# A change to a kernel

A Trainium2 kernel in raw Bass. Each change is traced through the code before it is run; then its result is given, and at the end why.

## The inputs

From the reference program:

~~~python
D_MODEL = 1024
BATCH = 1
SEQ = 2048
DEPTH = 1
CTX_LEN = 256
GRID_W = 64
W_LRU = D_MODEL // 2
W_POOL = D_MODEL // 4
W_CONF = D_MODEL // 4
W_MIX = W_LRU + W_POOL + W_CONF
LRU_HEADS = 8
LRU_HD = W_LRU // LRU_HEADS
LRU_CONV = 4
LRU_C = 8.0
POOL_WINDOWS = (2, 4, 8, 16)
POOL_GROUPS = len(POOL_WINDOWS)
POOL_GD = W_POOL // POOL_GROUPS
CONF_K = 31
IN_WIDTHS = (W_LRU, W_LRU, W_POOL, W_POOL, W_CONF, W_CONF, W_CONF)
N_IN = sum(IN_WIDTHS)
IN_SPLITS = tuple(int(v) for v in np.cumsum(IN_WIDTHS)[:-1])
EPS = 1e-6
LN_EPS = 1e-5
kernel_name = "hybrid_lru_pool_conformer_dit"
~~~

The reference program's inputs, by name, type and shape:

~~~text
x: float32 [1, 2048, 1024]
c: float32 [1, 1024]
ctx: float32 [1, 256, 1024]
c_ctx: float32 [1024]
w_mod: float32 [1, 1024, 3072]
b_mod: float32 [1, 3072]
g_pre: float32 [1, 1024]
w_in: float32 [1, 1024, 2304]
lru_conv_w: float32 [1, 4, 512]
lru_conv_b: float32 [1, 512]
lru_wa: float32 [1, 2, 8, 64, 64]
lru_ba: float32 [1, 2, 512]
lru_wx: float32 [1, 2, 8, 64, 64]
lru_bx: float32 [1, 2, 512]
lru_lambda: float32 [1, 2, 512]
pool_w: float32 [1, 4, 64, 64]
pool_scale: float32 [1, 256]
conf_dw: float32 [1, 31, 256]
conf_dw_b: float32 [1, 256]
conf_ln_g: float32 [1, 256]
conf_ln_b: float32 [1, 256]
conf_pw: float32 [1, 256, 256]
w_out: float32 [1, 1024, 1024]
g_post: float32 [1, 1024]
~~~

## The kernel

This version passes the check below. Parts that the changes do not touch are left out, as marked.

~~~python
import concourse.bass as bass
from concourse import mybir
from contextlib import ExitStack
P = 128
D = 1024
SEQ = 2048
CTX = 256
KD = D // P
CH = 512
NCH = SEQ // CH
TPC = CH // P
NT_IN = 18
V_LRU, G_LRU, V_POOL, G_POOL, V_CONF, GG_CONF, G_CONF = 0, 4, 8, 10, 12, 14, 16
N_LRU = 4
CONF_K = 31
HALO = CONF_K // 2
PHASES = 8
NPH = SEQ // PHASES
# ... lines 19 to 22 left out
PH = 8
# ... lines 24 to 36 left out
N_CU = N_LRU
CONV_FROM = 20
Z_SLOTS = 3
U_SLOTS = 2
def unit_list():
    units, convs = [], 0
    for n, (o, c) in enumerate(PROJECTIONS):
# ... lines 44 to 48 left out
UNITS = unit_list()
CONV_AT = [UNITS.index(("conv", g)) for g in range(N_CONV)]
PROJ_AT = [UNITS.index(u) for u in PROJECTIONS]
CONV_TILES = (V_CONF, V_CONF + 1, GG_CONF, GG_CONF + 1)
def unit_of(tile, chunk):
    return N_CU + UNITS.index((ORDER.index(tile), chunk))
# ... lines 55 to 58 left out
GATES_AFTER = [PROJ_AT[8 + 23 * q // 10] for q in range(STEPS)]
STEP_END = GATES_AFTER[1:] + [GATES_AFTER[-1] + 1]
WIDE = range(N_CU + 2 * NCH, N_CU + GATES_AFTER[-1] + 1)
PU_BANK = [(0, 1, 6, 7)[U % 4] if U in WIDE else U % 2 for U in range(N_CU + len(UNITS))]
# ... lines 63 to 72 left out
def mixer_kernel(nc, x, ctx, par, w_mod, b_gate, g_post, w_in, gate_w, pool_w, conv_dw, conf_pw, w_out,
# ... lines 74 to 79 left out
    with es:
# ... lines 81 to 97 left out
        xTh = fixed.take("xTh", [P, KD, SEQ], f32r)
        xTl = fixed.take("xTl", [P, KD, SEQ], f32r)
# ... lines 100 to 105 left out
        gacc = fixed.take("gacc", [P, D])
        onesk = fixed.take("onesk", [P, P])
# ... lines 108 to 160 left out
        py = a4.take("py", [P, CH])
# ... lines 162 to 170 left out
        def wo_hi(k):
            return xTh[:, k, 0:HALF]
        def wo_lo(k):
            return xTl[:, k, 0:HALF]
        def wo_raw(k):
            return xg[:, k, 0:HALF]
        def z_cols(c):
            return slice(HALF + c % 2 * CH, HALF + c % 2 * CH + CH)
        a6 = Area(r0, end)
        xres = a6.take("xres", [P, 2, D])
        tout = a6.take("tout", [P, 2, D])
        sqj = a6.take("sqj", [P, D])
        gbc = a6.take("gbc", [P, D])
        gpo = a6.take("gpo", [P, D])
        posr2 = a6.take("posr2", [P, 2, CH])
        posc2 = a6.take("posc2", [P, CH])
        def col(i, n=1):
            return sml[:, i:i + n]
        cs = col(0, 16)
        mo = 16
        kn, kp, k2 = col(48, 8), col(56, 8), col(64, 8)
        epsc, lnepsc = col(72), col(73)
        sq2 = col(74, 8)
        ssq = col(82, 4)
        rst = col(86, 8)
        carry = col(94, 2)
        lt = col(96, 32)
        ss2, ssum, rs2, rr2 = lt[:, 0:2], lt[:, 2:3], lt[:, 3:4], lt[:, 4:5]
        def par_col(name, i=0, n=1):
            return prm[:, PAR[name] + i:PAR[name] + i + n]
        bank = [es.enter_context(nc.psum_tensor(f"bank{i}", [P, CH], f32)) for i in range(8)]
        pu = [bank[b] for b in PU_BANK]
        gr = bank[2:4]
        gi_ = bank[4:6]
# ... lines 205 to 212 stand in the diff
        s_wm = [sem(f"wmod_in{m}") for m in range(8)]
        s_mrow, s_modT = sem("mod_rows"), sem("mod_turned")
        s_cs, s_mod, s_sc, s_kl = sem("silu_c"), sem("mod_psum"), sem("scales_ready"), sem("lru_consts")
        s_xin = [sem(f"x_in{g}") for g in range(NCH + 1)]
        s_pr, s_pad, s_pcd = sem("posrow_in"), sem("posrow_added"), sem("poscol_added")
        s_sqh, s_ssum, s_el = sem("squares_half"), sem("square_sums"), sem("exp_lam")
        s_oss = sem("out_square_sum")
        s_sq, s_sd, s_xh = sem("squares"), sem("rms_root"), sem("xhat_ready")
        s_tp, s_f, s_hh, s_hl = sem("transposed"), sem("modulated"), sem("hT_hi"), sem("hT_lo")
        s_wr, s_whi, s_wlo = [sem(f"w_raw_in{b}") for b in range(2)], sem("w_hi"), sem("w_lo")
        s_pu, s_ev = sem("unit_done"), sem("unit_evacuated")
        s_us = [sem(f"u_stored{b}") for b in range(U_SLOTS)]
        s_gz, s_gw, s_gwh, s_gwl = sem("gatew_zeroed"), sem("gatew_in"), sem("gatew_hi"), sem("gatew_lo")
        s_v, s_cv = [sem(f"v_in{b}") for b in range(2)], sem("convolved")
        s_sh, s_sl, s_pg, s_sig = sem("split_hi"), sem("split_lo"), sem("gates_done"), sem("sigmoids")
        s_aq, s_exp, s_m2, s_rt = sem("a_and_q"), sem("tanhs"), sem("one_minus_a2"), sem("roots")
        s_ix, s_st, s_ya, s_ys = sem("gated_input"), sem("scan_done"), sem("y_added"), sem("y_stored")
        s_czero, s_cgs, s_cz = sem("conf_zeroed"), sem("conf_sigmoid"), sem("conf_glu")
        s_czh, s_czl = sem("conf_z_hi"), sem("conf_z_lo")
        s_cl = [sem(f"conf_in{b}") for b in range(Z_SLOTS)]
        s_cwr, s_cwhi, s_cwlo = [sem(f"convw_in{b}") for b in range(2)], sem("convw_hi"), sem("convw_lo")
        s_dve = sem("dve_chain")
        s_pool = sem("pool_chain")
        s_tw, s_twz, s_twh, s_twl = sem("tailw_in"), sem("tailw_zero"), sem("tailw_hi"), sem("tailw_lo")
        s_ones = sem("ones_ready")
        s_la, s_mu, s_zc, s_lsq, s_var = sem("ln_in"), sem("ln_mean"), sem("ln_centred"), sem("ln_squares"), sem("ln_var")
        s_lsd, s_lzn, s_lsi, s_lhi, s_llo = sem("ln_root"), sem("ln_normed"), sem("ln_silu"), sem("ln_hi"), sem("ln_lo")
        s_lpw, s_lye, s_lys = sem("conf_product"), sem("conf_y"), sem("conf_y_stored")
        s_pa = sem("pair_sums")
# ... lines 242 to 248 stand in the diff
        s_om, s_osq, s_ort, s_ot = sem("out_product"), sem("out_squares"), sem("out_root"), sem("out_weighted")
        s_xr = [sem(f"xres_in{b}") for b in range(2)]
        s_xp, s_of = sem("xres_pos"), sem("out_final")
        s_out = [sem(f"out_stored{b}") for b in range(2)]
        s_p2c = sem("poscol2_in")
        block = es.enter_context(nc.Block())
        GROUPS = [("ctx", CTX // P)] + [(c, TPC) for c in range(NCH)]
        def tiles_before(g):
            return 0 if g == 0 else CTX // P + TPC * (g - 1)
        def group_cols(g):
            return (c3, c3 + CTX) if g == 0 else ((g - 1) * CH, g * CH)
        def rows(g, i, k0, k1):
            if g == 0:
                return cbuf[:, i, k0:k1, :]
            a = (g - 1) * CH + i * P
            return xg[:, k0:k1, a:a + P]
        def phases(ap, n):
            return ap.rearrange("p (j n) -> p j n", n=n)
        def by_phase(ap):
            return ap.rearrange("p (n j) -> p j n", j=PHASES)
        def low_place(g, k):
            return hcl[:, k, :] if g == 0 else xTl[:, k, (g - 1) * CH:g * CH]
        def slices(ap):
            return ap.rearrange("p (k j) -> p k j", j=P)
        def early_w(t):
            if t < 2:
                return wh[:, t], wl[:, t]
            a = c3 + CTX + (t - 2) * P
            return xTh[:, :, a:a + P], ewl[:, t - 2]
        W_JOBS = [(t, early_w(t)) for t in range(4)] + [(ORDER[o], (wh[:, o % 2], wl[:, o % 2])) for o in range(2, NT_IN)]
        def w_raw(w):
            return ewraw[:, w - 2] if w in (2, 3) else wraw[:, w % 2]
        LAST_OF = [max(n for n, (oo, c) in enumerate(UNITS) if oo == o) for o in range(NT_IN)]
        def w_slot_free(w):
            if w < 4:
                return 0
            return N_CU + LAST_OF[w - 4] + 1
        def w_split_at(w):
            last = LAST_OF[w - 4]
            return last + 2 if last + 2 <= GATES_AFTER[-1] else last + 1
        def w_job_of(o):
            return o if o < 2 else o + 2
        def step_chunks(s):
            return (None, None) if s == 0 else (s - 1, NCH - s)
        def xc_piece(c):
            return xc[:, 0:CTX] if c is None or c == "ctx" else xc[:, CTX + c * CH:CTX + (c + 1) * CH]
        LN_JOBS = list(range(NCH))
        POOL_JOBS = [(i, c) for c in range(NCH) for i in (0, 1)]
        rest = [("unit", n) for n in range(GATES_AFTER[-1] + 1, len(UNITS))]
        TAIL = [rest.pop(0) for _ in range(2)]
        for c in range(NCH + 1):
            now, after = c < NCH, c > 0
            TAIL += [("mu", c)] if now else []
            TAIL += [("swish", c - 1), ("pmm", 2 * c - 1)] if after else []
            TAIL.append(rest.pop(0))
            TAIL += [("pool", 2 * c)] if now else []
            TAIL.append(rest.pop(0))
            TAIL += [("var", c)] if now else []
# ... lines 307 to 327 stand in the diff
            sp.dma_start(prm[:], par).then_inc(s_par, 16)
            def load_rows(g):
                src = ctx if g == 0 else x[(g - 1) * CH:g * CH, :]
                for i in range(GROUPS[g][1]):
                    sp.dma_start(rows(g, i, 0, KD), src[i * P:(i + 1) * P, :].rearrange("p (k j) -> p k j", j=P)).then_inc(s_xin[g], 16)
            def load_pos(g):
                if g >= 2:
                    sp.wait_ge(s_pad, TPC * (g - 1))
                sp.dma_start(posr[:], pos_row[g - 1]).then_inc(s_pr, 16)
            def load_w(w):
                if w >= 2:
                    sp.wait_ge(s_wlo, w - 1)
                if w_slot_free(w):
                    sp.wait_ge(s_pu, w_slot_free(w))
                sp.dma_start(w_raw(w), w_in[W_JOBS[w][0]]).then_inc(s_wr[w % 2], 16)
            def store_out(n):
                sp.wait_ge(s_of, n + 1)
                if n + 1 < len(TILES):
                    sp.dma_start(out[n * P:(n + 1) * P, :], tout[:, n % 2, :]).then_inc(s_out[n % 2], 16)
                    return
                for h in range(2):
                    hs = slice(h * CH, (h + 1) * CH)
                    sp.wait_ge(s_of, n + 1 + h)
                    sp.dma_start(out[n * P:(n + 1) * P, hs], tout[:, n % 2, hs]).then_inc(s_out[n % 2], 16)
            for m in range(8):
                sp.dma_start(wm[:, m], w_mod[m]).then_inc(s_wm[m], 16)
                if m == 0:
                    load_w(0)
# ... lines 356 to 370 left out
            def store_u(U):
                sp.wait_ge(s_ev, U + 1)
                o, c = UNITS[U - N_CU] if U >= N_CU else (None, None)
                if U < N_CU:
# ... lines 375 to 383 left out
            def load_conv_w(j):
                if j >= 2:
                    sp.wait_ge(s_pu, N_CU + CONV_AT[j - 2] + 1)
                sp.dma_start(cwraw[:, j % 2], conv_dw[j]).then_inc(s_cwr[j % 2], 16)
            def load_conv_z(j):
                if j < Z_SLOTS:
                    sp.wait_ge(s_czero, 2)
                else:
                    sp.wait_ge(s_pu, N_CU + CONV_AT[j - Z_SLOTS] + 1)
                half, rows_ = divmod(j, P // GROUP_CH)
                for tile, dst in ((V_CONF + half, cz), (GG_CONF + half, cg)):
                    for c in range(NCH):
                        U = unit_of(tile, c)
# ... lines 397 to 406 left out
            def behind_store(n):
                for m in range(KD):
                    if n == GATE_PIECE_AT[m]:
                        if m:
                            sp.wait_ge(s_ga, m)
# ... lines 412 to 415 left out
            for U in range(N_CU):
                store_u(U)
            for n in range(GATES_AFTER[-1] + 1):
                if n == 0:
                    load_pos(4)
                behind_unit(n)
                store_u(N_CU + n)
                behind_store(n)
            def load_item(n):
                c, k = ITEMS[n]
                gt = (G_LRU + k) if k < 4 else (G_POOL + k - 4) if k < 6 else (G_CONF + k - 6)
                if n >= 3:
                    sp.wait_ge(s_zl, n - 2)
                elif n == 0:
                    sp.wait_ge(s_ys, 64 * N_LRU)
                if k == 4:
                    sp.wait_ge(s_pys, 32 * (c + 1))
                if k == 6:
                    sp.wait_ge(s_lys, 32 * (c + 1))
                U = unit_of(gt, c)
                sp.wait_ge(s_us[U % U_SLOTS], 16 * (U // U_SLOTS + 1))
                sp.dma_start(yb[:, n % 3, :], y_dram[k, :, c * CH:(c + 1) * CH]).then_inc(s_yg[n % 3], 16)
                sp.dma_start(gb[:, n % 3, :], u_dram[gt, :, c * CH:(c + 1) * CH]).then_inc(s_yg[n % 3], 16)
            def load_wo(k):
                if k == 0:
                    sp.wait_ge(s_pu, N_CU + HALF_DONE + 1)
                sp.dma_start(wo_raw(k), w_out[k * P:(k + 1) * P, :]).then_inc(s_wor[k], 16)
            for kind, n in TAIL:
                if kind == "item" and n + 3 < KD:
                    load_item(n + 3)
                if kind == "unit":
                    behind_unit(n)
# ... lines 448 to 457 stand in the diff
                    sp.dma_start(y_dram[4 + i, :, c * CH:(c + 1) * CH], pyo[:]).then_inc(s_pys, 16)
                if kind == "pw":
                    sp.wait_ge(s_lye, 2 * n + 2)
                    for i in range(2):
                        sp.dma_start(y_dram[6 + i, :, n * CH:(n + 1) * CH], ly[:, i, :]).then_inc(s_lys, 16)
            sp.wait_ge(s_lye, 2 * NCH)
            sp.wait_ge(s_lys, 32 * NCH)
            sp.wait_ge(s_pys, 32 * NCH)
            sp.dma_start(gbc[:], b_gate.partition_broadcast(P)).then_inc(s_gpo, 16)
            sp.dma_start(gpo[:], g_post.partition_broadcast(P)).then_inc(s_gpo, 16)
            sp.dma_start(posc2[:], pos_col).then_inc(s_p2c, 16)
            for kind, n in STAGE5:
                if kind == "item":
                    load_item(n)
                else:
                    if n >= 2:
                        sp.wait_ge(s_of, n - 1)
                    sp.dma_start(xres[:, n % 2, :], x[n * P:(n + 1) * P, :]).then_inc(s_xr[n % 2], 16)
                    sp.dma_start(posr2[:, n % 2, :], pos_row[n // TPC, :, n % TPC, :]).then_inc(s_xr[n % 2], 16)
                    if n >= 1:
                        store_out(n - 1)
            store_out(len(TILES) - 1)
            for b in range(2):
                sp.wait_ge(s_out[b], 16 * (len(TILES) // 2 + b))
        @block.gpsimd
        def _(pool):
            g = nc.gpsimd
            def round_hi(dst, src):
                return g.tensor_scalar(dst, src, 1.0, 1.0, ALU.mult, ALU.mult)
            g.memset(onesk[:], 1.0 / 256.0).then_inc(s_ones, 1)
# ... lines 488 to 497 left out
            def hi_group(gi, ks=range(KD)):
                a, b = group_cols(gi)
                for k in ks:
                    idx = 8 * gi + k
                    pool.wait_ge(s_f, idx + 1)
                    if gi == NCH and k == 0:
                        pool.wait_ge(s_pu, N_CU)
                    round_hi(xTh[:, k, a:b], fbuf[:, idx % 4, 0:b - a]).then_inc(s_hh, 1)
# ... lines 506 to 526 left out
            def load_v(p):
# ... lines 528 to 534 left out
                else:
                    a, b = max(c * CH - 2, 0), min((c + 1) * CH + 1, SEQ)
                    U = unit_of(V_LRU + t, NCH - 1)
# ... lines 538 to 541 left out
            def gate_w_hi(t):
# ... lines 543 to 547 left out
                for i, h in enumerate((slice(0, 64), slice(64, 128))):
                    round_hi(gwh[h, :, h], gwr[h]).then_inc(s_gwh, 1)
                    pool.wait_ge(s_gwh, 2 * t + i + 1)
            def split(q):
# ... lines 552 to 557 left out
                for d, c in enumerate(pieces):
                    round_hi(sph[:, d, 0:n], xc_piece(c)).then_inc(s_sh, 1)
                for d, c in enumerate(pieces):
# ... lines 561 to 563 left out
            def gated_input(q):
# ... lines 565 to 567 left out
                for d, c in enumerate((f, b)):
                    pool.wait_ge(s_sig, 4 * q + d + 3)
                    I = Ib[:, d, 0:n]
                    g.tensor_tensor(out=I, in0=I, in1=xc_piece(c), op=ALU.mult).then_inc(s_ix, 1)
            def add_y(q):
# ... lines 573 to 575 left out
                for d, c in enumerate(step_chunks(s)):
# ... lines 577 to 582 left out
            def conv_z_hi(j):
                pool.wait_ge(s_cz, j + 1)
                mid = slice(REACH, REACH + NPH)
                round_hi(czh[:, j % Z_SLOTS, mid], cz[:, j % Z_SLOTS, mid]).then_inc(s_czh, 1)
            W2 = CH + 2 * PH
            def load_pool(n):
# ... lines 589 to 591 left out
                U = unit_of(V_POOL + i, NCH - 1)
# ... lines 593 to 601 left out
            def load_ln(n):
                if n:
                    pool.wait_ge(s_zc, 2 * n)
                else:
                    for U in range(N_CU + CONV_AT[-1] + 1 - U_SLOTS, N_CU + CONV_AT[-1] + 1):
                        pool.wait_ge(s_us[U % U_SLOTS], 16 * (U // U_SLOTS + 1))
                part = slice(n * CH // PHASES, (n + 1) * CH // PHASES)
# ... lines 609 to 647 left out
            def pool_sums(n):
                pool.wait_ge(s_pool, zero_waits(n))
                pool.wait_ge(s_pvi, 16 * (n + 1))
                if n == 0:
                    pool.wait_ge(s_pu, N_CU + CONV_AT[-1] + 1)
                h = slice(64, 128)
# ... lines 654 to 668 left out
            def z_hi(n):
                c, k = ITEMS[n]
                pool.wait_ge(s_z, n + 1)
                if k == 0 and c < 2:
                    pool.wait_ge(s_pu, N_CU + (THREE_DONE if c == 0 else len(UNITS) - 1) + 1)
                if c >= 2 and k == 0:
                    pool.wait_ge(s_om, TPC * (c - 1))
                round_hi(xTh[:, k, z_cols(c)], yb[:, n % 3, :]).then_inc(s_zh, 1)
# ... lines 677 to 688 left out
            for kind, n in TAIL:
# ... lines 690 to 701 left out
                if kind == "item":
                    z_hi(n)
            for kind, n in STAGE5:
                if kind == "item":
# ... lines 706 to 715 left out
        def _(act):
# ... lines 717 to 729 left out
            def squares(gi):
                for i in range(GROUPS[gi][1]):
# ... lines 732 to 743 left out
                    for h, done in ((0, s_sqh), (1, s_sq)):
                        a.activation(slices(junk[h][:]), rows(gi, i, 4 * h, 4 * h + 4), ACT.Square,
# ... lines 746 to 761 left out
            def evac(U):
# ... lines 763 to 765 left out
                o, c = UNITS[U - N_CU] if U >= N_CU else (None, None)
                if U < N_CU:
                    ins = a.activation(ustage[:, U % U_SLOTS, 0:CTX], pu[U][:, 0:CTX], ACT.Copy)
                elif o == "conv":
                    ins = a.activation(ustage[:, U % U_SLOTS, 0:NPH], pu[U][:, 0:NPH], ACT.Identity,
                                       bias=par_col("conf_dw_b", c))
                elif ORDER[o] in CONV_TILES:
                    ins = a.activation(phases(ustage[:, U % U_SLOTS, :], CH // PHASES), by_phase(pu[U][:]), ACT.Copy)
                else:
                    ins = a.activation(ustage[:, U % U_SLOTS, :], pu[U][:], ACT.Copy)
                ins.then_inc(s_ev, 1)
# ... lines 777 to 811 left out
            def conv_w_hi(j):
                act.wait_ge(s_cwr[j % 2], 16 * (j // 2 + 1))
                if j >= 2:
                    act.wait_ge(s_pu, N_CU + CONV_AT[j - 2] + 1)
# ... lines 816 to 835 left out
            for gi in range(1, NCH + 1):
# ... lines 837 to 841 left out
                evac(N_CU + 2 * gi - 2)
# ... lines 843 to 846 left out
                evac(N_CU + 2 * gi - 1)
            def unit_side(n):
# ... lines 849 to 854 left out
                evac(N_CU + n)
# ... lines 856 to 869 left out
            def pool_evac(m):
# ... lines 871 to 874 left out
                a.activation(pyo[:], pmb[m % 2][:], ACT.Copy, scale=par_col("pool_scale", i)).then_inc(s_pye, 1)
            def ln_squares(m):
                for i in range(2):
# ... lines 878 to 880 left out
                    a.activation(lq[:, i, :], lr[:, m % 2, i, :], ACT.Square).then_inc(s_lsq, 1)
# ... lines 882 to 899 left out
            def out_weights_hi(k):
                act.wait_ge(s_wor[k], 16)
                if k == 0:
                    act.wait_ge(s_pu, N_CU + HALF_DONE + 1)
                a.activation(wo_hi(k), wo_raw(k), ACT.Copy).then_inc(s_woh, 1)
            def gate_silu(m):
                act.wait_ge(s_yg[m % 3], 32 * (m // 3 + 1))
                a.activation(gb[:, m % 3, :], gb[:, m % 3, :], ACT.Silu).then_inc(s_sg, 1)
            for kind, m in TAIL:
                if kind == "unit":
                    unit_side(m)
                if kind == "mu":
                    ln_squares(m)
                if kind == "var":
                    ln_root(m)
                if kind == "swish":
                    ln_swish(m)
                if kind == "wo":
                    out_weights_hi(m)
                if kind == "item":
                    gate_silu(m)
                if kind == "pmm":
                    pool_evac(m)
                if kind == "pw":
                    conf_evac(m)
            for kind, m in STAGE5:
                if kind == "item":
                    gate_silu(m)
                else:
                    if m:
                        act.wait_ge(s_oss, m)
# ... lines 931 to 937 stand in the diff
        @block.vector
        def _(dve):
            v = nc.vector
            chain = [0]
            def link(ins):
                chain[0] += 1
                ins.then_inc(s_dve, 1)
                dve.wait_ge(s_dve, chain[0])
            def stt(out, in0, sc, in1, op0, op1):
                return v.scalar_tensor_tensor(out=out, in0=in0, scalar=sc, in1=in1, op0=op0, op1=op1)
            v.memset(epsc, EPS).then_inc(s_kl, 1)
            v.memset(lnepsc, LN_EPS).then_inc(s_kl, 1)
            dve.wait_ge(s_el, 2)
            e, y, y2, sr = lt[:, 8:16], lt[:, 0:8], lt[:, 16:24], lt[:, 24:32]
            link(v.tensor_scalar(y2, e, 2.0, None, ALU.add))
            link(v.reciprocal(y2, y2))
            link(v.tensor_tensor(out=y, in0=e, in1=y2, op=ALU.mult))
            link(v.tensor_tensor(out=y2, in0=y, in1=y, op=ALU.mult))
            link(v.tensor_scalar(sr, y2, 1.0 / 21.0, 1.0 / 19.0, ALU.mult, ALU.add))
            for j in range(17, 0, -2):
                link(v.tensor_tensor(out=sr, in0=sr, in1=y2, op=ALU.mult))
                link(v.tensor_scalar(sr, sr, 1.0 / j, None, ALU.add))
            link(v.tensor_tensor(out=sr, in0=sr, in1=y, op=ALU.mult))
            link(v.tensor_scalar(y, par_col("lam", 0, 8), -1.0, 0.0, ALU.mult, ALU.max))
            link(stt(sr, sr, 2.0, y, ALU.mult, ALU.add))
            link(v.tensor_scalar(kp, sr, 8.0, None, ALU.mult))
            link(v.tensor_scalar(k2, sr, -16.0, None, ALU.mult))
            v.tensor_scalar(kn, sr, -8.0, None, ALU.mult).then_inc(s_kl, 1)
# ... lines 966 to 975 left out
            def normalise(gi):
# ... lines 977 to 980 left out
                link(v.reciprocal(rst[:, 4:4 + n], rst[:, 0:n]))
                for i in range(n):
                    r = rows(gi, i, 0, KD)
                    ins = v.tensor_scalar(r, r, rst[:, 4 + i:5 + i], None, ALU.mult)
                ins.then_inc(s_xh, 1)
            def lo_group(gi, ks=range(KD)):
                a, b = group_cols(gi)
                for k in ks:
                    idx = 8 * gi + k
                    dve.wait_ge(s_hh, idx + 1)
                    v.tensor_tensor(out=low_place(gi, k), in0=fbuf[:, idx % 4, 0:b - a],
                                    in1=xTh[:, k, a:b].bitcast(f32), op=ALU.subtract).then_inc(s_hl, 1)
            def mod_rows(blocks):
                for m in blocks:
                    dve.wait_ge(s_mod, 2 * m + 2)
                    v.tensor_copy(mrow[:, m * CH:(m + 1) * CH], bank[4 + m][0:2, :]).then_inc(s_mrow, 1)
            def scales():
                dve.wait_ge(s_modT, 4)
                m = bank[0][:, 0:32].rearrange("p (m s) -> p s m", s=2)
                for s, off in ((0, mo), (1, mo + 16)):
                    link(stt(col(off, 8), m[:, s, 8:16], 1.0, par_col("b_mod", 8, 8), ALU.add, ALU.add))
                    link(v.tensor_tensor(out=col(off, 8), in0=col(off, 8), in1=par_col("g_pre", 0, 8), op=ALU.mult))
                    link(v.tensor_tensor(out=col(off + 8, 8), in0=m[:, s, 0:8], in1=par_col("b_mod", 0, 8), op=ALU.add))
# ... lines 1004 to 1028 left out
            def gate_w_lo(t):
                for i, h in enumerate((slice(0, 64), slice(64, 128))):
# ... lines 1031 to 1033 left out
            def conv(p):
# ... lines 1035 to 1039 left out
                if c in ("ctx", 0):
                    link(v.memset(vb[:, 0:2], 0.0))
                if c in ("ctx", NCH - 1):
                    link(v.memset(vb[:, 2 + n:3 + n], 0.0))
# ... lines 1044 to 1047 left out
                link(v.tensor_scalar(dst, vb[:, 0:n], w[0], par_col("conv_b", t), ALU.mult, ALU.add))
                link(stt(dst, vb[:, 1:1 + n], w[1], dst, ALU.mult, ALU.add))
                link(stt(dst, vb[:, 2:2 + n], w[2], dst, ALU.mult, ALU.add))
                stt(dst, vb[:, 3:3 + n], w[3], dst, ALU.mult, ALU.add).then_inc(s_cv, 1)
                dve.wait_ge(s_cv, p + 1)
            def one_minus_a2(q):
                n = CTX if q % (NCH + 1) == 0 else CH
                for d in range(2):
                    dve.wait_ge(s_exp, 2 * q + d + 1)
                    stt(Qb[:, d, 0:n], Qb[:, d, 0:n], 1.0, gr[d][:, 0:n], ALU.add, ALU.mult).then_inc(s_m2, 1)
            def scans(q):
                t, s = divmod(q, NCH + 1)
                n = CTX if s == 0 else CH
                for d, c in enumerate(step_chunks(s)):
# ... lines 1062 to 1064 left out
                    link(v.tensor_tensor(out=I, in0=I, in1=Qb[:, d, 0:n], op=ALU.mult))
# ... lines 1066 to 1071 left out
                    A, B, O = Ab[:, d, 0:n], I, o
                    if d:
                        A, B, O = A[:, ::-1], B[:, ::-1], o[:, ::-1]
                    ins = v.tensor_tensor_scan(out=O, data0=A, data1=B, initial=0.0 if s == 0 else carry[:, d:d + 1],
                                               op0=ALU.mult, op1=ALU.add)
                    if s == NCH:
                        ins.then_inc(s_st, 1)
                    else:
                        link(ins)
# ... lines 1081 to 1083 left out
            def conv_glu(j):
                dve.wait_ge(s_cgs, j + 1)
                mid = slice(REACH, REACH + NPH)
                v.tensor_tensor(out=cz[:, j % Z_SLOTS, mid], in0=cz[:, j % Z_SLOTS, mid], in1=cg[:, j % Z_SLOTS, mid],
                                op=ALU.mult).then_inc(s_cz, 1)
            def conv_z_lo(j):
                dve.wait_ge(s_czh, j + 1)
                mid = slice(REACH, REACH + NPH)
                v.tensor_tensor(out=czl[:, j % Z_SLOTS, mid], in0=cz[:, j % Z_SLOTS, mid], in1=czh[:, j % Z_SLOTS, mid].bitcast(f32),
                                op=ALU.subtract).then_inc(s_czl, 1)
            def gate_sum(m):
                dve.wait_ge(s_wg, 16 * (m + 1))
                acc = gacc[:, m * P:(m + 1) * P]
                link(v.tensor_scalar(acc, wgp[:, 0, :], cs[:, 0:1], None, ALU.mult))
                for k in range(1, KD - 1):
                    link(stt(acc, wgp[:, k, :], cs[:, 2 * k:2 * k + 1], acc, ALU.mult, ALU.add))
                k = KD - 1
                stt(acc, wgp[:, k, :], cs[:, 2 * k:2 * k + 1], acc, ALU.mult, ALU.add).then_inc(s_ga, 1)
# ... lines 1102 to 1142 left out
            def pool_diff(n):
# ... lines 1144 to 1146 left out
                else:
                    W2, up, add = CH + 2 * PH, slice(64, 128), ALU.add
                    dve.wait_ge(s_pool, sum((cc == 0) + (cc == NCH - 1) for ii, cc in POOL_JOBS[:n + 1]))
                    dve.wait_ge(s_pvi, 16 * (n + 1))
                    link(v.tensor_tensor(out=pa[:, 0:W2 - 1], in0=pv[:, 0:W2 - 1], in1=pv[:, 1:W2], op=add))
                    link(v.tensor_tensor(out=pb[:, 0:W2 - 3], in0=pa[:, 0:W2 - 3], in1=pa[:, 2:W2 - 1], op=add))
                    link(v.tensor_tensor(out=pa[:, 0:W2 - 7], in0=pb[:, 0:W2 - 7], in1=pb[:, 4:W2 - 3], op=add))
                    link(v.tensor_tensor(out=pb[up, 0:W2 - 15], in0=pa[up, 0:W2 - 15], in1=pa[up, 8:W2 - 7], op=add))
# ... lines 1155 to 1158 left out
                for h, w, src in ((slice(0, 64), w_lo_, pa), (slice(64, 128), w_hi_, pb)):
                    o = PH - w // 2
                    if c == 0:
                        link(v.tensor_tensor(out=src[h, o:o + 8], in0=src[h, o:o + 8],
                                             in1=prm[h, PAR["pool_edge"] + 16 * i:PAR["pool_edge"] + 16 * i + 8], op=ALU.mult))
                    if c == NCH - 1:
                        link(v.tensor_tensor(out=src[h, o + CH - 8:o + CH], in0=src[h, o + CH - 8:o + CH],
                                             in1=prm[h, PAR["pool_edge"] + 16 * i + 8:PAR["pool_edge"] + 16 * i + 16], op=ALU.mult))
                    ins = stt(py[h, :], src[h, o:o + CH], 1.0 / w, pv[h, PH:PH + CH], ALU.mult, ALU.subtract)
                ins.then_inc(s_pd, 1)
# ... lines 1169 to 1174 left out
            def ln_norm(n):
                dve.wait_ge(s_lsd, n + 1)
                link(v.reciprocal(lvar[:], lvar[:]))
                for i in range(2):
                    z = lr[:, n % 2, i, :]
                    v.tensor_tensor(out=z, in0=z, in1=lvar[:], op=ALU.mult).then_inc(s_lzn, 1)
# ... lines 1181 to 1185 left out
            def out_weights_lo(k):
                dve.wait_ge(s_woh, k + 1)
                v.tensor_tensor(out=wo_lo(k), in0=wo_raw(k), in1=wo_hi(k).bitcast(f32), op=ALU.subtract).then_inc(s_wol, 1)
            def z_item(n):
                c, k = ITEMS[n]
                dve.wait_ge(s_sg, n + 1)
                z = yb[:, n % 3, :]
                v.tensor_tensor(out=z, in0=z, in1=gb[:, n % 3, :], op=ALU.mult).then_inc(s_z, 1)
                dve.wait_ge(s_zh, n + 1)
                v.tensor_tensor(out=xTl[:, k, z_cols(c)], in0=z, in1=xTh[:, k, z_cols(c)].bitcast(f32),
                                op=ALU.subtract).then_inc(s_zl, 1)
            for kind, n in TAIL:
                if kind == "unit" and done_w < len(W_JOBS) and n == w_split_at(done_w):
                    w_lo(done_w)
                    done_w += 1
                if kind == "pool":
                    pool_diff(n)
                    if n == 0:
                        tail_w_lo()
                if kind == "mu":
                    ln_centre(n)
                if kind == "var":
                    ln_norm(n)
                if kind == "swish":
                    ln_lo(n)
                if kind == "wo":
                    out_weights_lo(n)
                if kind == "item":
                    z_item(n)
            dve.wait_ge(s_gpo, 32)
            dve.wait_ge(s_gmm, 2)
# ... lines 1217 to 1223 stand in the diff
                else:
                    if n >= 2:
                        dve.wait_ge(s_out[n % 2], 16 * (n // 2))
                    for h in range(2):
                        hs = slice(h * CH, (h + 1) * CH)
# ... lines 1229 to 1235 stand in the diff
                    dve.wait_ge(s_ot, 2 * n + 2)
                    dve.wait_ge(s_xp, 2 * n + 2)
                    last = n + 1 == len(TILES)
                    for cols in ((slice(0, CH), slice(CH, D)) if last else (slice(0, D),)):
                        stt(tout[:, n % 2, cols], tout[:, n % 2, cols], rr2, xres[:, n % 2, cols],
                            ALU.mult, ALU.add).then_inc(s_of, 1)
        @block.tensor
        def _(pe):
            mm = nc.tensor.matmul
            def mm3(out, wh_, wl_, xh_, xl_, first, last):
                mm(out, wh_, xh_, start=first, stop=False)
                mm(out, wh_, xl_, start=False, stop=False)
                return mm(out, wl_, xh_, start=False, stop=last)
            pe.wait_ge(s_cs, 1)
            for m in range(8):
                pe.wait_ge(s_wm[m], 16)
                for k in range(KD):
                    ins = mm(bank[4 + m // 2][0:2, (m % 2) * 256:(m % 2) * 256 + 256], cs[:, 2 * k:2 * k + 2],
                             wm[:, m, k, :], start=(k == 0), stop=(k == KD - 1))
                ins.then_inc(s_mod, 1)
            pe.wait_ge(s_id, 2)
            for m in range(4):
                pe.wait_ge(s_mrow, m + 1)
                for j in range(4):
                    mt = 4 * m + j
                    ins = nc.tensor.transpose(bank[0][:, 2 * mt:2 * mt + 2], mrow[:, mt * P:(mt + 1) * P], ident[0:2, 0:2])
                ins.then_inc(s_modT, 1)
            def transposes(gi, ks=range(KD)):
# ... lines 1264 to 1266 left out
                for k in ks:
# ... lines 1268 to 1270 left out
                    for i in range(GROUPS[gi][1]):
                        ins = nc.tensor.transpose(tp[idx % 4][:, i * P:(i + 1) * P],
                                                  rows(gi, i, k, k + 1)[:, 0, :], ident[:])
                    ins.then_inc(s_tp, 1)
            def project(U, h, l, xh, xl, n):
                if evacuations_before(U):
                    pe.wait_ge(s_ev, evacuations_before(U))
                for k in range(KD):
                    ins = mm3(pu[U][:, 0:n], h[:, k, :], l[:, k, :], xh[:, k], xl[:, k], k == 0, k == KD - 1)
                ins.then_inc(s_pu, 1)
            def unit(n):
                o, c = UNITS[n]
                if o == "conv":
                    U = N_CU + n
                    pe.wait_ge(s_cwlo, c + 1)
                    pe.wait_ge(s_czl, c + 1)
                    pe.wait_ge(s_ev, evacuations_before(U))
                    for m in range(SHIFTS):
                        ins = mm3(pu[U][:, 0:NPH], cwh[:, c % 2, m, :], cwl[:, c % 2, m, :], czh[:, c % Z_SLOTS, m:m + NPH],
                                  czl[:, c % Z_SLOTS, m:m + NPH], m == 0, m == SHIFTS - 1)
                    ins.then_inc(s_pu, 1)
# ... lines 1292 to 1295 left out
                cols = slice(c * CH, (c + 1) * CH)
                project(N_CU + n, wh[:, o % 2], wl[:, o % 2], xTh[:, :, cols], xTl[:, :, cols], CH)
            def gates(q):
# ... lines 1299 to 1305 left out
                    pe.wait_ge(s_m2, 2 * q)
                for m in range(4):
                    d = 0 if s == 0 else m // 2
                    b = gi_[m // 2] if m % 2 else gr[m // 2]
                    ins = mm3(b[:, 0:n], gwh[:, m, :], gwl[:, m, :], sph[:, d, 0:n], spl[:, d, 0:n], True, True)
                ins.then_inc(s_pg, 1)
            first, second = range(0, KD // 2), range(KD // 2, KD)
            transposes(0)
            transposes(1, first)
            pe.wait_ge(s_sc, 1)
            pe.wait_ge(s_hl, 8)
            for U in range(N_CU):
                pe.wait_ge(s_wlo, U + 1)
                h, l = early_w(U)
                project(U, h, l, xTh[:, :, c3:c3 + CTX], hcl[:], CTX)
                if U == 0:
                    transposes(1, second)
            for gi in range(1, NCH + 1):
                if gi < NCH:
                    transposes(gi + 1, first)
                unit(2 * gi - 2)
                if gi < NCH:
                    transposes(gi + 1, second)
                unit(2 * gi - 1)
            q = 0
            for n in range(2 * NCH, GATES_AFTER[-1] + 1):
                unit(n)
                if q < STEPS and GATES_AFTER[q] == n:
# ... lines 1334 to 1342 stand in the diff
                        pe.wait_ge(s_zc, 2 * n)
                    else:
                        pe.wait_ge(s_ones, 1)
                        pe.wait_ge(s_m2, 2 * STEPS)
                    for i in range(2):
                        ins = mm(lmu[:], onesk[:], la[:, i, :], start=(i == 0), stop=(i == 1))
                    ins.then_inc(s_mu, 1)
                if kind == "var":
                    pe.wait_ge(s_lsq, 2 * n + 2)
                    if n:
                        pe.wait_ge(s_lzn, 2 * n)
                    for i in range(2):
                        ins = mm(lvar[:], onesk[:], lq[:, i, :], start=(i == 0), stop=(i == 1))
                    ins.then_inc(s_var, 1)
                if kind == "pw":
                    pe.wait_ge(s_twl, 2)
                    pe.wait_ge(s_llo, 2 * n + 2)
                    if n:
                        pe.wait_ge(s_lye, 2 * n)
                    for m in range(2):
                        for k in range(2):
                            ins = mm3(lpo[m][:], pcwh[:, 2 * k + m, :], pcwl[:, 2 * k + m, :], lsh[:, k, :], lsl[:, k, :],
                                      k == 0, k == 1)
                        ins.then_inc(s_lpw, 1)
                if kind == "pmm":
                    i, c = POOL_JOBS[n]
                    pe.wait_ge(s_twl, 2)
                    pe.wait_ge(s_pdl, n + 1)
                    if n >= 2:
                        pe.wait_ge(s_pye, n - 1)
# ... lines 1373 to 1409 stand in the diff
    omega = (np.float32(1.0) / (np.float32(10000.0) ** (np.arange(q, dtype=np.float32) / np.float32(q)))).astype(np.float32)
    def enc(p):
        ang = p.astype(np.float32)[:, None] * omega[None, :]
        return np.concatenate([np.sin(ang), np.cos(ang)], axis=-1).astype(np.float32)
    row = enc(np.arange(SEQ) // 64).reshape(NCH, TPC, P, D // 2).transpose(0, 2, 1, 3)
    return np.ascontiguousarray(row), enc(np.arange(P) % 64)
def pool_edges():
    import numpy as np
    e = np.ones((P, 2, 2, PH), np.float32)
    for i, h, w in ((0, 0, 2), (0, 1, 4), (1, 0, 8), (1, 1, 16)):
        for t in range(PH):
            e[64 * h:64 * h + 64, i, 0, t] = w / min(w, t + w // 2)
            back = PH - t
            e[64 * h:64 * h + 64, i, 1, t] = w / min(w, back + w // 2)
    return e.reshape(P, 32)
def banded(w):
    import numpy as np
    out = np.zeros((N_CONV, GROUP_CH, PHASES, SHIFTS, GROUP_CH, PHASES), w.dtype)
    grouped = w.reshape(CONF_K, N_CONV, GROUP_CH)
    for m in range(SHIFTS):
        for j in range(PHASES):
            for i in range(PHASES):
                k = PHASES * (m - REACH) + j - i + HALO
                if 0 <= k < CONF_K:
                    for c in range(GROUP_CH):
                        out[:, c, j, m, c, i] = grouped[k, :, c]
    return out.reshape(N_CONV, P, SHIFTS, P)
def kernel(**inputs):
# ... lines 1438 to 1477 left out
~~~

## The check

Each version is built for the chip and then run in the instruction-level simulator with its race detector on. The run must end, and the outputs must be finite and agree with the reference within bounds. A version can fail by a data race, a semaphore race, a deadlock, NaN or inf, wrong values, a read of memory that it has not written, or a refusal by the build. The simulator fills memory that was never written with NaN and refuses most reads of bytes that still belong to an earlier tile. The race detector takes semaphore waits and drains, with what follows from them, as order. Queue order serves between TensorE's matmuls and transposes, except in the row-tile case below; on another engine it does not order a compute instruction's write after an earlier compute instruction's read, whatever the distance. It also counts as data races, when nothing orders them, two engines on one PSUM bank and 32-partition quadrant, reads included; two matmuls from different row tiles of one tiling mode into one bank and quadrant; and two Pool instructions in which different Q7 cores both read or both write the same 16 partitions, the cores being counted from each operand's start partition. A wait on an engine's compute instruction covers its earlier compute instructions. Most reads of SBUF or PSUM bytes last written under another tensor's name are refused, padding included.

## Change 1, to the kernel above

~~~diff
--- before.py
+++ after.py
@@ -205,8 +205,8 @@
         tp = bank[4:8]
         junk = bank[2:4]
         lmu, lvar, lpo, pmb = bank[2], bank[3], bank[4:6], bank[6:8]
-        ob = [bank[2:4], bank[4:6], bank[6:8]]
-        gob = bank[0:2]
+        ob = [bank[2:4], bank[4:6], bank[0:2], bank[6:8]]
+        gob = bank[6:8]
         def sem(name):
             return es.enter_context(nc.semaphore(name))
         s_par, s_id, s_posc = sem("params_in"), sem("ident_ready"), sem("poscol_in")
@@ -242,7 +242,7 @@
         s_pvi, s_psm, s_pd, s_pdh, s_pdl = sem("pool_in"), sem("pool_sums"), sem("pool_diff"), sem("pool_hi"), sem("pool_lo")
         s_pmm, s_pye, s_pys = sem("pool_product"), sem("pool_y"), sem("pool_y_stored")
         s_wor, s_woh, s_wol = [sem(f"wo_in{k}") for k in range(KD)], sem("wo_hi"), sem("wo_lo")
-        s_gmm, s_gpo = sem("gate_product"), sem("gpost_in")
+        s_gmm, s_gpo, s_gbc = sem("gate_product"), sem("gpost_in"), sem("gate_row_ready")
         s_wg, s_ga = sem("wgate_in"), sem("gate_summed")
         s_yg = [sem(f"yg_in{b}") for b in range(3)]
         s_sg, s_z, s_zh, s_zl = sem("gate_silu"), sem("z_ready"), sem("z_hi"), sem("z_lo")
@@ -307,21 +307,20 @@
             TAIL += [("pw", c - 1)] if after else []
             TAIL += [("pool", 2 * c + 1), ("pmm", 2 * c), rest.pop(0)] if now else []
         HALF_DONE, THREE_DONE = PROJ_AT[-5], PROJ_AT[-3]
-        side = [("wo", k) for k in range(KD)] + [("item", k) for k in range(KD)]
+        BEHIND = [[("wo", k) for k in range(5)], [("item", 0), ("item", 1), ("wo", 5)],
+                  [("item", 2), ("wo", 6), ("item", 3)], [("wo", 7)] + [("item", k) for k in range(4, KD)]]
         while rest:
             TAIL.append(rest.pop(0))
-            behind = 0 if TAIL[-1][1] < HALF_DONE else 4 if TAIL[-1][1] < THREE_DONE else 3
-            TAIL += side[:behind]
-            side = side[behind:]
-        TAIL += side
+            TAIL += BEHIND.pop(0) if len(rest) < 4 else []
         ITEMS = [(c, k) for c in range(NCH) for k in range(KD)]
         TILES = [(c, i) for c in range(NCH) for i in range(TPC)]
         def products(n, h):
             return n + 1 + h if n + 1 == len(TILES) else n + 1
-        STAGE5 = []
+        TOGETHER = 3
+        STAGE5 = [("item", KD + k) for k in range(KD)]
         for n, (c, i) in enumerate(TILES):
             STAGE5.append(("tile", n))
-            if c + 1 < NCH:
+            if 0 < c < NCH - 1:
                 STAGE5 += [("item", (c + 1) * KD + m) for m in range(3 * i, min(3 * i + 3, KD))]
         @block.sync
         def _(sp):
@@ -448,10 +447,12 @@
                     store_u(N_CU + n)
                     behind_store(n)
                     if n == HALF_DONE:
-                        for k in range(KD):
+                        for k in range(4):
                             load_wo(k)
                         for k in range(3):
                             load_item(k)
+                        for k in range(4, KD):
+                            load_wo(k)
                 if kind == "pmm":
                     i, c = POOL_JOBS[n]
                     sp.wait_ge(s_pye, n + 1)
@@ -931,7 +932,7 @@
                         act.wait_ge(s_osq, 2 * m)
                     for h in range(2):
                         act.wait_ge(s_om, products(m, h))
-                        a.activation(sqj[:, h * CH:(h + 1) * CH], ob[m % 3][h][:], ACT.Square,
+                        a.activation(sqj[:, h * CH:(h + 1) * CH], ob[m % 4][h][:], ACT.Square,
                                      accum_out=ss2[:, h:h + 1]).then_inc(s_osq, 1)
                     act.wait_ge(s_oss, m + 1)
                     a.activation(rs2, ssum, ACT.Sqrt, bias=epsc, scale=1.0 / D).then_inc(s_ort, 1)
@@ -1217,7 +1218,12 @@
             for h in range(2):
                 hs = slice(h * CH, (h + 1) * CH)
                 link(stt(gbc[:, hs], gob[h][:], 256.0, gbc[:, hs], ALU.mult, ALU.add))
-                link(v.tensor_tensor(out=gbc[:, hs], in0=gbc[:, hs], in1=gpo[:, hs], op=ALU.mult))
+                ins = v.tensor_tensor(out=gbc[:, hs], in0=gbc[:, hs], in1=gpo[:, hs], op=ALU.mult)
+                if h == 0:
+                    link(ins)
+                else:
+                    ins.then_inc(s_gbc, 1)
+                    dve.wait_ge(s_gbc, 1)
             for kind, n in STAGE5:
                 if kind == "item":
                     z_item(n)
@@ -1229,7 +1235,7 @@
                         dve.wait_ge(s_osq, 2 * n + h + 1)
                         if h:
                             v.tensor_tensor(out=ssum, in0=ss2[:, 0:1], in1=ss2[:, 1:2], op=ALU.add).then_inc(s_oss, 1)
-                        v.tensor_tensor(out=tout[:, n % 2, hs], in0=ob[n % 3][h][:], in1=gbc[:, hs],
+                        v.tensor_tensor(out=tout[:, n % 2, hs], in0=ob[n % 4][h][:], in1=gbc[:, hs],
                                         op=ALU.mult).then_inc(s_ot, 1)
                     dve.wait_ge(s_ort, n + 1)
                     link(v.reciprocal(rr2, rs2))
@@ -1334,9 +1340,16 @@
                     gates(q)
                     q += 1
             assert q == STEPS
+            def gate_row():
+                pe.wait_ge(s_ga, KD)
+                pe.wait_ge(s_pye, 2 * NCH)
+                for h in range(2):
+                    mm(gob[h][:], onesk[:], gacc[:, h * CH:(h + 1) * CH], start=True, stop=True).then_inc(s_gmm, 1)
             for kind, n in TAIL:
                 if kind == "unit":
                     unit(n)
+                    if n == THREE_DONE:
+                        gate_row()
                 if kind == "mu":
                     pe.wait_ge(s_la, 32 * (n + 1))
                     if n:
@@ -1373,37 +1386,40 @@
                     else:
                         pe.wait_ge(s_ev, WIDE.stop)
                     mm3(pmb[n % 2][:], pwh[:, i, :], pwl[:, i, :], pdh[:], pdl[:], True, True).then_inc(s_pmm, 1)
+            def product(n, k, h):
+                c, i = TILES[n]
+                zs = slice(z_cols(c).start + i * P, z_cols(c).start + (i + 1) * P)
+                hs = slice(h * CH, (h + 1) * CH)
+                return mm3(ob[n % 4][h][:], xTh[:, k, zs], xTl[:, k, zs], wo_hi(k)[:, hs], wo_lo(k)[:, hs],
+                           k == 0, k == KD - 1)
             pe.wait_ge(s_lye, 2 * NCH)
-            pe.wait_ge(s_pye, 2 * NCH)
-            def gate_row():
-                pe.wait_ge(s_ga, KD)
-                pe.wait_ge(s_ev, N_CU + len(UNITS))
-                for h in range(2):
-                    mm(gob[h][:], onesk[:], gacc[:, h * CH:(h + 1) * CH], start=True, stop=True).then_inc(s_gmm, 1)
-            for n, (c, i) in enumerate(TILES):
-                if n >= 3:
-                    pe.wait_ge(s_ot, 2 * (n - 2))
-                zs = slice(z_cols(c).start + i * P, z_cols(c).start + (i + 1) * P)
-                def product(k, h):
-                    hs = slice(h * CH, (h + 1) * CH)
-                    return mm3(ob[n % 3][h][:], xTh[:, k, zs], xTl[:, k, zs], wo_hi(k)[:, hs], wo_lo(k)[:, hs],
-                               k == 0, k == KD - 1)
+            pe.wait_ge(s_ev, N_CU + len(UNITS))
+            for k in range(KD):
+                pe.wait_ge(s_zl, k + 1)
+                pe.wait_ge(s_wol, k + 1)
+                for n in range(TOGETHER):
+                    for h in range(2):
+                        ins = product(n, k, h)
+                    if k == KD - 1:
+                        ins.then_inc(s_om, 1)
+            for n in range(TOGETHER, len(TILES)):
+                c, i = TILES[n]
+                if n == 3:
+                    pe.wait_ge(s_gbc, 1)
+                else:
+                    pe.wait_ge(s_ot, 2 * (n - 3))
                 if n + 1 == len(TILES):
                     for h in range(2):
                         for k in range(KD):
-                            ins = product(k, h)
+                            ins = product(n, k, h)
                         ins.then_inc(s_om, 1)
                     continue
                 for k in range(KD):
                     if i == 0:
                         pe.wait_ge(s_zl, KD * c + k + 1)
-                    if n == 0:
-                        pe.wait_ge(s_wol, k + 1)
                     for h in range(2):
-                        ins = product(k, h)
+                        ins = product(n, k, h)
                 ins.then_inc(s_om, 1)
-                if n == 0:
-                    gate_row()
 def position_tables():
     import numpy as np
     q = D // 4
~~~

### Trace

1. The diff, in order.
 - `ob` becomes four pairs: banks 2-3, 4-5, 0-1, 6-7. `gob` moves from banks 0-1 to 6-7.
 - A new semaphore `s_gbc`.
 - `BEHIND` fixes which `wo` and `item` entries follow the last TAIL units. `STAGE5` starts with items 8..15, and later items follow tiles of c = 1 and 2.
 - SP at HALF_DONE: `load_wo` 0..3, `load_item` 0..2, `load_wo` 4..7.
 - ACT and DVE index `ob[m % 4]` and `ob[n % 4]`.
 - The last `gbc` instruction increments `s_gbc`.
 - PE: `gate_row` runs after unit THREE_DONE, tiles 0..2 run together over k, and the waits of tiles 3..15 change.

2. TAIL count. STEPS comes from N_LRU steps of NCH+1, so 20, and GATES_AFTER[-1] is PROJ_AT[8 + 437//10] = PROJ_AT[51]. With 18·4 = 72 projections, 20 remain if no conv follows. Pops are 2, then 2 for each of five c, then one more for four c: 16. Four are left, PROJ_AT[-4]..[-1]. After each pop `len(rest)` is 3, 2, 1, 0, so all four BEHIND lists are used: wo 0..4; items 0, 1, wo 5; item 2, wo 6, item 3; wo 7, items 4..7. Every wo and item 0..7 appears once, in increasing order, so the cumulative waits on `s_wol` and `s_zl` keep their meaning.

3. Can item 0, now right behind THREE_DONE, block the last two units? `z_hi(0)` waits `s_pu` for THREE_DONE, which PE reaches before anything later. SP has already issued `load_item(0..2)` at HALF_DONE. At item 0 SP waits `s_zl >= 1` for load 3, which DVE gives after Pool's `s_zh`. ACT handles items 0, 1 and wo 5, then evacuates unit -2. SP then stores it, waits `s_zl >= 3` at item 2 and `s_zl >= 4` at item 3, with load 3 issued at item 0. Load 7 waits `s_zl >= 5`; load 4 was issued at item 1. All queues walk one list, and each load is issued three items ahead. No cycle appears. The `s_pys >= 32` and `s_lys >= 32` waits are met by stores of earlier TAIL entries.

4. Do `load_wo(4..7)` behind `load_item(0)` starve ACT at wo 4? `load_item(0)` waits `s_ys` and stores already earlier in SP's list. The main steps feeding y precede these last units. The left-out lines place the y store exactly; nothing printed makes it need wo 4 or unit -4's evacuation. The HALF_DONE wait still precedes every wo load, since `load_wo(0)` comes first.

5. `gate_row` after THREE_DONE writes banks 6 and 7. Who used them before? WIDE units end at GATES_AFTER[-1]; afterwards `PU_BANK` is `U % 2`. Then `pmb`: pmm 7 stands in the c = 4 round, before the last four units, and ACT reads both banks. `pe.wait_ge(s_pye, 2 * NCH)` is 8, all eight reads. The unit just issued is in bank 0 or 1, so no evacuation wait is needed. By the Trainium skill on PSUM, two engines must be kept apart per bank and quadrant; the wait does this.

6. Can those two waits hang? `s_pye` 8 needs only ACT's earlier entries. For `s_ga >= KD`, DVE's printed TAIL loop calls no `gate_sum`; the call site is left out, but PE's pmm 7 already needs DVE's TAIL `pool_diff(7)`, after the main loop. `onesk` was waited with `s_ones` at mu 0. Thus `gacc` is complete before the two products.

7. `s_gbc`. DVE waits `s_gmm >= 2`, reads `gob[0]`, multiplies, reads `gob[1]`, each linked. The final multiply increments `s_gbc` to 1 and DVE waits for it, so tile 0's reads of `gbc` are ordered, as the Trainium skill's VectorE page demands for a same-engine read after write. PE's tile 3, the first use of `ob[3]` in banks 6-7, waits `s_gbc >= 1`, past both bank reads. Could that hang? DVE reaches it after TAIL with `s_gpo` 32. SP issues those loads before STAGE5, after waits on `s_lye`, `s_lys`, `s_pys`, none of which needs a tile product.

8. Was gbc's place in area a6 protected by the old list order? SP still waits on `s_lye`, `s_lys` and `s_pys` right before it loads `gbc`, as before.

9. The first three tiles. PE waits `s_lye` 8: `lpo` banks 4-5 are read, and through `s_lpw`, `s_llo` and `s_lzn` DVE's last uses of `lvar` and `lmu` in banks 2-3 are over. `s_ev` at N_CU + len(UNITS) frees banks 0-1. Six accumulation groups stay open together over k = 0..7. Would `start` at k = 0 clear another group? By the Trainium skill's PSUM page it clears one 2 KiB bank; each group has its own bank, so each keeps its bits. At k the waits are `s_zl`, `s_wol >= k+1`; zl follows zh and wol follows woh. `s_om` becomes 1, 2, 3 at k = 7, matching `products(n, h)` = n+1.

10. Tiles 3..15. Tile 4 uses ob[0] and waits `s_ot >= 2`, tile 0's two reads; each follows ACT's `s_osq`. Tile 8 waits 10, tiles 0..4. Tile 15 waits 24, tiles 0..11, and uses ob[3], last read by tile 11. It gives `s_om` 16 and 17, as ACT waits. Tiles 4, 8, 12 wait `s_zl` KD*c+k+1.

11. STAGE5 coverage: items 8..15 first; after tiles 4, 5, 6 items 16-18, 19-21, 22-23 and none after 7; likewise 24..31 for c = 2. Does item 16 overwrite z of chunk 0 early? `z_hi(16)` waits `s_om >= 4`, and item 24 waits 8. Item 8 waits all units on `s_pu`.
 Deadlock test: item 8's load waits `s_zl >= 6`, item 15's 13, neither dependent on a tile. Load 19 waits 17, so DVE must pass tile 4, whose xres SP has loaded. Tile 8 on PE needs items 16..23 and tile 4, both before tile 8 on DVE.

12. Output side: `s_osq`, `s_oss`, `s_ort`, `tout` and `s_out` counts stay per tile. At any time ACT and DVE read finished banks, with DVE on half h only after ACT's half h. One semaphore is added to roughly 136, below the 256 on the core, of which some are reserved.

13. The riskiest new access is tile 3 writing banks 6-7 after the gate row was placed there; `pe.wait_ge(s_gbc, 1)` closes it, and `s_pye` 8 closes the gate row's own write. No open fault remains. Residual risk lies in left-out call sites and unit order. The forecast is a pass.

Verdict before the run: it passes the check (chance of passing: 88 in 100).

### Result

The version passed the check.

## Why change 1 passed

A near version deadlocked:

~~~text
DeadlockException: Deadlock detected!
simulate(): machine quiescent with 29 timeline(s) still parked — deadlock:
  core 0 I-1543: parked on SemWait { wait: SyncWait { sync_type: semaphore, id: 223, ant_name: Some("z_ready"), wait_mode: sem_ge_imm, wait_value: Some(9), wait_reg: None }, receive_overhead_ns: 8 }
  core 0 I-2833: parked on SemWait { wait: SyncWait { sync_type: semaphore, id: 221, ant_name: Some("yg_in2"), wait_mode: sem_ge_imm, wait_value: Some(96), wait_reg: None }, receive_overhead_ns: 8 }
[cut]
~~~

From that version to this one:

~~~diff
--- before.py
+++ after.py
@@ -308,10 +308,9 @@
             TAIL += [("pool", 2 * c + 1), ("pmm", 2 * c), rest.pop(0)] if now else []
         HALF_DONE, THREE_DONE = PROJ_AT[-5], PROJ_AT[-3]
-        BEHIND = [[("wo", 0), ("wo", 1), ("wo", 2)], [("wo", 3), ("wo", 4)], [("item", 0), ("item", 1), ("wo", 5)],
+        BEHIND = [[("wo", k) for k in range(5)], [("item", 0), ("item", 1), ("wo", 5)],
                   [("item", 2), ("wo", 6), ("item", 3)], [("wo", 7)] + [("item", k) for k in range(4, KD)]]
         while rest:
             TAIL.append(rest.pop(0))
-            if TAIL[-1][1] >= HALF_DONE:
-                TAIL += BEHIND.pop(0)
+            TAIL += BEHIND.pop(0) if len(rest) < 4 else []
         ITEMS = [(c, k) for c in range(NCH) for k in range(KD)]
         TILES = [(c, i) for c in range(NCH) for i in range(TPC)]
~~~

The easiest place to break was the hand-written `BEHIND` table in `TAIL`. Twenty projections follow `GATES_AFTER[-1]`, taking `STEPS` as 20. The fixed part of `TAIL` pops 2 + 5·2 + 4 = 16, so the `while rest` loop sees only the last four units. `HALF_DONE`, `PROJ_AT[-5]`, was the sixteenth pop and is already gone.

The passing table has four lists, and `BEHIND.pop(0) if len(rest) < 4 else []` pops at lengths 3, 2, 1, 0. Every wo and every item 0..7 is therefore issued.

The near version had five lists but still only four pops. Its last list, wo 7 and items 4..7, was dropped. Loads 0..2 and those behind items 0..3 reach load 6. `STAGE5` begins at item 8, whose load waits `s_zl` at 6, while only four items had run. The message fits: `yg_in2` at 96 is 32·(8//3 + 1), ACT's `gate_silu(8)`, and `z_ready` at 9 is Pool's `z_hi(8)`. SP's park on `s_zl` is likely, since the print is cut.

The rule comes from the code: a `wait_ge` needs that many increments to be issued. Banks 6-7 are kept safe by `pe.wait_ge(s_pye, 2 * NCH)` before `gate_row` and `pe.wait_ge(s_gbc, 1)` before tile 3.

The trace in hindsight. The forecast was right. Step 2 decided it: 16 pops leave four units, four lists are used, and every item 0..7 appears once. Steps 3 and 11 then carry the `s_zl` counts across into `STAGE5`, the place where the near version parked. 

Step 2 took `STEPS` and the absence of late convs from left-out lines. Step 4 left the place of the y stores open, and step 6 relied on an unseen `gate_sum` call. The pass settles these for the simulator; a run on a chip is not run.

To carry over. When a schedule is rewritten as a table consumed by pops, count the pops against the table's entries and check that every numbered item is issued before later waits count on it, especially where the unit named in a condition was already popped earlier.
